# A change to a kernel

A Trainium2 kernel in raw Bass. Each change is traced through the code before it is run; then its result is given, and at the end why.

## The inputs

From the reference program:

~~~python
D_MODEL = 1024
BATCH = 1
SEQ = 512
DEPTH = 1
CHUNK = 64
QBLK = 128
N_HEADS_A = 4
HEAD_DIM_A = 64
V_DIM_A = 2 * HEAD_DIM_A
ATTN_WIDTH = N_HEADS_A * V_DIM_A
CONV_WIDTH = D_MODEL // 2
CONV_K = 31
N_REL_BUCKETS = 32
REL_MAX_DIST = 128
N_GROUPS = 8
EXPERTS_PER_GROUP = 8
N_EXPERTS = N_GROUPS * EXPERTS_PER_GROUP
TOP_K = 2
D_EXPERT = D_MODEL // 2
MOE_BLK = 128
EPS = 1e-6
Q_COLS = N_HEADS_A * 2 * HEAD_DIM_A
K_COLS = N_HEADS_A * 2 * HEAD_DIM_A
V_COLS = ATTN_WIDTH
GLU_COLS = 2 * CONV_WIDTH
GATE_COLS = 2 * D_MODEL
IN_COLS = Q_COLS + K_COLS + V_COLS + GLU_COLS + GATE_COLS
kernel_name = "hybrid_diffattn_conformer_hmoe_block"
_drawn_inputs = setup_inputs
def setup_inputs(seed: int = 0) -> dict:
    key = jax.random.key(seed)
    ks = jax.random.split(key, 26)
    def nrm(k, shape, scale):
        return jax.random.normal(k, shape, jnp.float32) * scale
    L, D = DEPTH, D_MODEL
    return {
        "x": nrm(ks[0], (BATCH, SEQ, D), 1.0),
        "w_in": nrm(ks[1], (L, D, IN_COLS), D ** -0.5),
        "lambda_q1": nrm(ks[2], (L, HEAD_DIM_A), 0.1),
        "lambda_k1": nrm(ks[3], (L, HEAD_DIM_A), 0.1),
        "lambda_q2": nrm(ks[4], (L, HEAD_DIM_A), 0.1),
        "lambda_k2": nrm(ks[5], (L, HEAD_DIM_A), 0.1),
        "g_subln": 1.0 + nrm(ks[6], (L, V_DIM_A), 0.02),
        "rel_bias": nrm(ks[7], (N_REL_BUCKETS, N_HEADS_A), 0.2),
        "w_attn_up": nrm(ks[8], (L, ATTN_WIDTH, D), ATTN_WIDTH ** -0.5),
        "w_dw": nrm(ks[9], (L, CONV_K, CONV_WIDTH), CONV_K ** -0.5),
        "b_dw": nrm(ks[10], (L, CONV_WIDTH), 0.02),
        "g_conv_ln": 1.0 + nrm(ks[11], (L, CONV_WIDTH), 0.02),
        "b_conv_ln": nrm(ks[12], (L, CONV_WIDTH), 0.02),
        "w_conv_pw2": nrm(ks[13], (L, CONV_WIDTH, D), CONV_WIDTH ** -0.5),
        "b_conv_pw2": nrm(ks[14], (L, D), 0.02),
        "w_out": nrm(ks[15], (L, D, D), D ** -0.5),
        "g_mix": 1.0 + nrm(ks[16], (L, D), 0.02),
        "g_ffn": 1.0 + nrm(ks[17], (L, D), 0.02),
        "w_router_group": nrm(ks[18], (L, D, N_GROUPS), D ** -0.5),
        "b_router_group": nrm(ks[19], (L, N_GROUPS), 0.01),
        "w_router_expert": nrm(ks[20], (L, D, N_EXPERTS), D ** -0.5),
        "b_router_expert": nrm(ks[21], (L, N_EXPERTS), 0.01),
        "w_exp_gate": nrm(ks[22], (L, N_EXPERTS, D, D_EXPERT), D ** -0.5),
        "w_exp_up": nrm(ks[23], (L, N_EXPERTS, D, D_EXPERT), D ** -0.5),
        "w_exp_down": nrm(ks[24], (L, N_EXPERTS, D_EXPERT, D), D_EXPERT ** -0.5),
        "g_final": 1.0 + nrm(ks[25], (D,), 0.02),
    }
def setup_inputs(seed=0):
    import zlib
    import numpy as np
    out = dict(_drawn_inputs(seed))
    spreads = {}
    factors = {'g_subln': 10.534,
     'g_conv_ln': 13.082,
     'b_conv_ln': 13.62,
     'b_conv_pw2': 10.194,
     'b_router_group': 25.118,
     'b_router_expert': 30.363,
     'g_final': 7.924,
     'lambda_k2': 2.728,
     'g_ffn': 5.582}
    for name, (base, spread) in spreads.items():
        noise = np.random.default_rng([zlib.crc32(name.encode()), seed]).standard_normal(out[name].shape)
        drawn = base * np.exp(spread * noise) if base else spread * noise
        out[name] = __import__('jax').numpy.asarray(drawn.astype(out[name].dtype))
    for name, factor in factors.items():
        out[name] = (out[name] * factor).astype(out[name].dtype)
    return out
~~~

## The kernel

This version passes the check below. Parts that the changes do not touch are left out, as marked.

~~~python
import math
from contextlib import ExitStack
import numpy as np
import concourse.bass as bass
from concourse import mybir
F32 = mybir.dt.float32
I32 = mybir.dt.int32
U32 = mybir.dt.uint32
F32R = mybir.dt.float32r
ALU = mybir.AluOpType
ACT = mybir.ActivationFunctionType
X = mybir.AxisListType.X
P = 128
SEQ, D = 512, 1024
T = SEQ // P
KD = D // P
CHUNK = 64
HEADS, HD, VD = 4, 64, 128
CW = 512
KC = CW // P
TAPS = 31
# ... lines 22 to 25 left out
DE = 512
BLK = 64
AHEAD = 2
# ... lines 29 to 31 left out
WORK = 64 + 2 * SEQ * KD + BLK * KD
NW = 512
# ... lines 34 to 40 left out
VEC, NVEC = {}, 0
# ... lines 42 to 44 left out
CONST = {}
# ... lines 46 to 81 left out
def plan():
# ... lines 83 to 85 left out
    tiles += [("q", m) for m in range(HEADS)] + [("k", m) for m in range(HEADS)]
# ... lines 87 to 93 left out
    tiles += [("yc", 0), ("yc", 1)] + [("oT", h) for h in range(HEADS)]
    for m in range(KD):
        tiles += [("yc", m + 2)] * (m < KD - 2) + [("ya", m)]
    for t in range(T):
        tiles += [("out", 2 * t), ("out", 2 * t + 1)]
        if t:
            tiles += [("hT", 2 * t - 2), ("hT", 2 * t - 1)]
    tiles += [("hT", 2 * T - 2), ("hT", 2 * T - 1)]
# ... lines 102 to 113 stand in the diff
              ("gate", 4 * int(name[1]) + j) if name[0] == "g" and name[1:].isdigit() else (name, j)
              for name, j in PIECES]
BY_SCALAR = 24
def place_user(n):
    if PIECES[n][0] == "v" or n < 4:
        return None
    return PIECE_TILE[n - 8 if PIECES[n][0] == "g0" else n - 4]
def conv_groups():
    done, groups = [0] * KC, []
# ... lines 123 to 135 left out
def block_kernel(nc, a, out):
    def ap(name):
        return a[name]
    y_dram = nc.dram_tensor("expert_rows", [4 * SEQ, D // 2], F32, kind="Internal").ap()
    bias_dram = nc.dram_tensor("bias_rows", [HEADS, 5 * P], F32, kind="Internal").ap()
    with ExitStack() as ctx:
        def sb(name, shape, dt=F32):
            return ctx.enter_context(nc.sbuf_tensor("sb_" + name, shape, dt))
        def overlaid(name, shape):
            with nc.sbuf_tensor("sb_" + name + "_r", shape, F32R) as rounded:
                pass
            return sb(name, shape), rounded
        def ps(name, shape):
            return ctx.enter_context(nc.psum_tensor("ps_" + name, shape, F32))
        def sem(name):
            return ctx.enter_context(nc.semaphore(name))
        consts = sb("consts", [P, NCONST])
# ... lines 153 to 160 stand in the diff
        pad = work[:, 6144:6144 + KC * (SEQ + TAPS - 1)].rearrange("p (c s) -> p c s", s=SEQ + TAPS - 1)
        hTs = work[:, 128:128 + KD * (2 * SEQ + BLK)]
        g_ffn = sb("g_ffn", [P, D])
        small = sb("small", [P, 512])
        rows29 = sb("rows29", [NVEC, P])
        taps_row = sb("taps_row", [TAPS, CW])
        rb_sb = sb("rb_sb", [BUCKETS, HEADS])
        lam_in = sb("lam_in", [P, 4, HD])
        w_r = sb("w_r", [P, KD, GROUPS + NE])
        b_r = sb("b_r", [P, GROUPS + NE])
        vec = sb("vec", [P, NVEC])
        taps = sb("taps", [P, KC, TAPS])
        def const(name, rows=P):
            at, w = CONST[name]
            return consts[0:rows, at:at + w]
        ident = const("ident")
        ring = weights[:, 6:12, :, :].rearrange("p (r a) b c -> p r (a b) c", r=NRING)
        ring_r = weights_r[:, 6:12, :, :].rearrange("p (r a) b c -> p r (a b) c", r=NRING)
        dense = weights[:, 0:6, :, :].rearrange("p a b c -> p (a b c)")
        dense_r = weights_r[:, 0:6, :, :].rearrange("p a b c -> p (a b c)")
        gates = dense[:, 0:16 * SEQ].rearrange("p (m s) -> p m s", s=SEQ)
        w_high = {name: ring_r[:, 2, :, :] for name in CHUNKS[:9]}
        w_high["v"] = dense_r[:, 8 * SEQ:16 * SEQ].rearrange("p (c n) -> p c n", n=NW)
        def high_of(n):
            at = (n % 4) * P
            return w_high[PIECES[n][0]][:, :, at:at + P]
        qT = dense[:, 16 * SEQ:20 * SEQ].rearrange("p (m s) -> p m s", s=SEQ)
        kT = dense[:, 20 * SEQ:24 * SEQ].rearrange("p (m s) -> p m s", s=SEQ)
        w_low = {name: ring_r[:, PLACE[name], :, :] for name in CHUNKS[:9]}
        hT_low = x_r[:, :, :].rearrange("p t d -> p (t d)").rearrange("p (c s) -> p c s", s=SEQ)
        xn = dense[:, 0:T * D].rearrange("p (t d) -> p t d", t=T)
        sig_b = scratch[:, 0:2048].rearrange("p (m s) -> p m s", s=SEQ)
        s_sb = scratch[:, 0:2048].rearrange("p (b m s) -> p b m s", b=2, m=2)
# ... lines 194 to 200 stand in the diff
        rows_sb = scratch[:, 768:1280]
        hTb = scratch[:, 1280:1792].rearrange("p (c s) -> p c s", s=P)
        gsig = scratch[:, 2048:2304]
        act = scratch[:, 2304:2560]
        act_jf = act.rearrange("p (f j) -> p j f", j=2)
        actT = scratch[:, 2560:2816].rearrange("p (c s) -> p c s", s=P)
        y_sb = scratch[:, 2816:3840].rearrange("p (b s) -> p b s", b=2)
        g_fin = g_ffn
        def h2T(t):
            return scratch[:, t * D:(t + 1) * D].rearrange("p (c s) -> p c s", s=P)
        spare = [work[:, 1152:8320], 0]
        def temp(*shape, rows=P):
# ... lines 213 to 241 left out
        ps_oT = ps("oT", [P, P])
# ... lines 243 to 248 left out
        in_ring = [sem(f"in_ring{i}") for i in range(NRING)]
        in_router = sem("in_router")
        bias_out, in_strip = sem("bias_out"), sem("in_strip")
        tile_done = sem("tile_done")
        bank_out = [sem(f"bank_out{i}") for i in range(NBANK)]
        link_v = sem("link_v")
        link_s = sem("link_s")
        x_sq, x_rms, xn_ready = sem("x_sq"), sem("x_rms"), sem("xn_ready")
        tick_set = sem("tick_set")
# ... lines 258 to 263 stand in the diff
        scores_done = sem("scores_done")
        max_ready, exp_ready = sem("max_ready"), sem("exp_ready")
        a_ready, aT_done, aT_ready = sem("a_ready"), sem("aT_done"), sem("aT_ready")
# ... lines 267 to 269 left out
        ln_ready, u_ready = sem("ln_ready"), sem("u_ready")
        gate_ready, merged = sem("gate_ready"), sem("merged")
        x2_sq, x2_rms = sem("x2_sq"), sem("x2_rms")
        h2_ready = sem("h2_ready")
        logits_done, g_exp_in, g_exp = sem("logits_done"), sem("g_exp_in"), sem("g_exp")
        e_exp_in, e_exp = sem("e_exp_in"), sem("e_exp")
        hot_ready, count_done, rank_done = sem("hot_ready"), sem("count_done"), sem("rank_done")
# ... lines 277 to 282 stand in the diff
        hTb_done, hTb_ready = sem("hTb_done"), sem("hTb_ready")
        gsig_ready, act_ready = sem("gsig_ready"), sem("act_ready")
        actT_done, actT_ready = sem("actT_done"), sem("actT_ready")
# ... lines 286 to 299 left out
        lam_dot, lam_e, neg_lam, gsub = cols(2), cols(2), cols(1), cols(1)
# ... lines 301 to 308 left out
        start_i = sb("start_i", [1, MAXB], I32)
        slots = sb("slots", [P, MAXB])
        idx = sb("idx", [P, 2], U32)
        tick = sb("tick", [1, 3])
        osq_junk = sb("osq_junk", [P, 2, P])
        sq2 = sb("sq2", [P, 2, SEQ])
        ln = sb("ln", [P, SEQ])
# ... lines 316 to 318 left out
        chunk_src = {
            "glu_b": w_in[:, :, OG + CW:OG + 2 * CW], "glu_a": w_in[:, :, OG:OG + CW],
            "q": w_in[:, :, OQ:OQ + NW], "k": w_in[:, :, OK:OK + NW], "v": w_in[:, :, OV:OV + NW],
        }
        for j in range(4):
# ... lines 324 to 330 stand in the diff
            if isinstance(b, int):
                return slice(6 * (b % 2) + i, 6 * (b % 2) + i + n)
            return bass.ds(6 * (b & 1) + i, n)
        def chunk(name):
            i = PLACE[name]
            if name in ("up", "pw2"):
                return ring[:, i, :, :].rearrange("p (c h) n -> p c (h n)", c=KC)
            return ring[:, i, :, :]
        def chunk_ready(eng, name):
            before = [c for c in CHUNKS[:CHUNKS.index(name)] if PLACE[c] == PLACE[name]]
            eng.wait_ge(in_ring[PLACE[name]], 16 * (len(before) + 1))
        def tile_ready(eng, kind, m):
            eng.wait_ge(tile_done, AT[kind, m] + 1)
        def copied(kind, m):
            return bank_out[AT[kind, m] % NBANK]
        def tile_out(eng, kind, m):
            eng.wait_ge(copied(kind, m), AT[kind, m] // NBANK + 1)
        def bank_of(kind, m):
            return bank[AT[kind, m] % NBANK]
        STEPS = HEADS * T
        block = ctx.enter_context(nc.Block())
        @block.sync
        def _(sp):
            for t in range(T):
                sp.dma_start(x[:, t, :], ap("x")[0, t * P:(t + 1) * P, :]).then_inc(in_x[t], 16)
            sp.wait_ge(in_const, 16)
            sp.wait_ge(in_small, 16 * (len(VEC_ROWS) + 2))
            for n, name in enumerate(CHUNKS):
# ... lines 359 to 361 left out
                elif before:
                    tile_ready(sp, *LAST_TILE[before[-1]])
                if name in ("up", "pw2"):
                    src = ap("w_attn_up" if name == "up" else "w_conv_pw2")[0].rearrange("(c p) n -> p c n", p=P)
                    sp.dma_start(chunk(name), src).then_inc(in_ring[PLACE[name]], 16)
                else:
                    sp.dma_start(chunk(name), chunk_src[name]).then_inc(in_ring[PLACE[name]], 16)
                if name == "q":
                    sp.dma_start(g_ffn[:, :], ap("g_ffn")[0].partition_broadcast(P)).then_inc(in_router, 16)
                    sp.dma_start(b_r[:, 0:GROUPS], ap("b_router_group")[0].partition_broadcast(P)).then_inc(in_router, 16)
                    sp.dma_start(b_r[:, GROUPS:], ap("b_router_expert")[0].partition_broadcast(P)).then_inc(in_router, 16)
                    sp.dma_start(w_r[:, :, 0:GROUPS],
                                 ap("w_router_group")[0].rearrange("(p c) n -> p c n", c=KD)).then_inc(in_router, 16)
                    sp.dma_start(w_r[:, :, GROUPS:],
                                 ap("w_router_expert")[0].rearrange("(p c) n -> p c n", c=KD)).then_inc(in_router, 16)
# ... lines 377 to 405 stand in the diff
            with sp.Fori(0, nblk) as i:
                e = sp.value_load(small_i[0:1, bass.ds(i, 1)], min_val=0, max_val=NE - 1)
                for third in range(3):
                    if third == 0:
# ... lines 410 to 419 stand in the diff
                dst = dense[:, t * 2048:(t + 1) * 2048]
                sp.dma_start(dst, y_dram[4 * t * P:4 * (t + 1) * P, :].rearrange("(p r) n -> p (r n)", r=4))\
                    .then_inc(in_y[t], 16)
            for t in range(T):
                sp.wait_ge(fin_ready, t + 1)
                sp.dma_start(out[0, t * P:(t + 1) * P, :], x[:, t, :]).then_inc(out_done, 16)
            sp.wait_ge(out_done, 16 * T)
        @block.gpsimd
        def _(pool):
            pool.memset(pad[:, :, 0:TAPS - 1], 0.0).then_inc(pad_zero, 1)
            pool.memset(hTs[:, 2 * SEQ * KD:], 0.0).then_inc(pad_zero, 1)
            pool.memset(tick[:, 0:2], 0.0).then_inc(tick_set, 1)
            pool.wait_ge(tick_set, 1)
            def split(n):
                name, j = PIECES[n]
                raw = chunk(name)[:, :, j * P:(j + 1) * P]
                high = high_of(n)
                if n < BY_SCALAR:
                    pool.wait_ge(high_s, n + 1)
                else:
                    chunk_ready(pool, name)
                    tile_ready(pool, *place_user(n))
                    pool.tensor_copy(high, raw).then_inc(high_g, 1)
                    pool.wait_ge(high_g, n + 1 - BY_SCALAR)
                pool.tensor_tensor(w_low[name][:, :, j * P:(j + 1) * P], raw, high.bitcast(F32), ALU.subtract).then_inc(w_split, 1)
            for n in range(len(PIECES)):
                split(n)
                if n == 2:
                    pool.wait_ge(rb_ready, 2)
                    pool.dma_start(bias_dram, scratch[0:HEADS, 0:5 * P]).then_inc(bias_out, 16)
                if n == 3:
                    pool.wait_ge(bias_out, 16)
                    for h in range(HEADS):
                        row = bias_dram[h, 0:SEQ]
# ... lines 454 to 459 stand in the diff
                pool.wait_ge(tick_set, b + 1)
                pool.tensor_tensor(tick[:, 1:2], tick[:, 0:1], tick[:, 0:1], ALU.mult).then_inc(tick_set, 1)
                pool.indirect_dma_start(
                    out=y_dram, out_offset=bass.IndirectOffsetOnAxis(ap=idx[:, parity:parity + 1], axis=0),
                    in_=y_sb[:, parity, :], in_offset=None, bounds_check=4 * SEQ - 1,
                    oob_is_err=False).then_inc(y_out[parity], 16)
            def release(b, parity, count):
                pool.wait_ge(y_out[parity], 16 * count)
                if not (isinstance(b, int) and b == 0):
# ... lines 469 to 483 left out
        def _(act_e):
# ... lines 485 to 490 left out
            at = 0
            for name, rows in VEC_ROWS:
                src = {"g_mix": "g_mix", "b_pw2": "b_conv_pw2", "b_dw": "b_dw", "g_ln": "g_conv_ln",
                       "b_ln": "b_conv_ln", "g_sub": "g_subln"}[name]
                act_e.dma_start(rows29[at:at + rows, :], ap(src)[0].rearrange("(r p) -> r p", p=P)).then_inc(in_small, 16)
# ... lines 496 to 505 left out
            act_e.activation(scratch[0:HEADS, 0:512], ps_s[0:HEADS, 0, :], ACT.Copy).then_inc(rb_ready, 1)
            act_e.activation(scratch[0:HEADS, 512:640], ps_s[0:HEADS, 1, 0:P], ACT.Copy).then_inc(rb_ready, 1)
            def high_part(n):
# ... lines 509 to 512 left out
                act_e.activation(high_of(n), chunk(name)[:, :, j * P:(j + 1) * P], ACT.Copy).then_inc(high_s, 1)
            act_e.wait_ge(vec_ready, 1)
            for c in range(KD):
                tile_ready(act_e, "xT", c)
                act_e.activation(hT[:, c, :], bank_of("xT", c)[:, :], ACT.Copy,
                                 scale=vec[:, VEC["g_mix"] + c:VEC["g_mix"] + c + 1]).then_inc(hT_high, 1)
# ... lines 519 to 523 left out
            for n, (name, m) in enumerate(GLU):
                if name == "glu_b":
                    tile_ready(act_e, "glu_b", m)
                    act_e.activation(sig_b[:, m, :], bank_of("glu_b", m)[:, :], ACT.Sigmoid)\
                        .then_inc(copied("glu_b", m), 1)
# ... lines 529 to 536 left out
            for m in range(HEADS):
                tile_ready(act_e, "k", m)
                act_e.activation(kT[:, m, :], bank_of("k", m)[:, :], ACT.Copy).then_inc(copied("k", m), 1)
                for n in range(16, 20) if m == 0 else ():
                    high_part(n)
            for t in range(T):
                tile_ready(act_e, "v", t)
                act_e.activation(v_sb[:, t, :], bank_of("v", t)[:, :], ACT.Copy).then_inc(copied("v", t), 1)
# ... lines 545 to 554 left out
            def copy_aT(s):
# ... lines 556 to 559 left out
                act_e.activation(aT[:, s % 2, 0:n], ps_t[:, 0:n], ACT.Copy).then_inc(aT_ready, 1)
            def keep_o(s):
                act_e.wait_ge(o_done, s + 1)
                act_e.activation(o_raw[:, s, :], ps_o[:, 0:P], ACT.Copy).then_inc(o_copied, 1)
                if s >= 2:
                    act_e.wait_ge(o_sq, s - 1)
                act_e.activation(osq_junk[:, s % 2, :], ps_o[:, 0:P], ACT.Square,
                                 scale=VD ** -0.5, accum_out=osq[:, s:s + 1]).then_inc(o_sq, 1)
            for s in range(STEPS + 1):
# ... lines 569 to 572 left out
                if s == STEPS - 1:
                    for c in range(KC):
                        act_e.wait_ge(ln_ready, c + 1)
                        act_e.activation(conv[:, c, :], conv[:, c, :], ACT.Silu,
                                         scale=vec[:, VEC["g_ln"] + c:VEC["g_ln"] + c + 1],
                                         bias=vec[:, VEC["b_ln"] + c:VEC["b_ln"] + c + 1]).then_inc(u_ready, 1)
                if s < STEPS:
                    tile_ready(act_e, "gate", s)
                    act_e.activation(gates[:, s, :], bank_of("gate", s)[:, :], ACT.Copy).then_inc(copied("gate", s), 1)
                if s == 7:
                    for c in range(KC):
# ... lines 584 to 586 left out
                        act_e.activation(sq2[:, c % 2, :], conv[:, c, :], ACT.Square, scale=CW ** -0.5)\
                            .then_inc(sq_ready, 1)
                if s == 9:
                    tile_ready(act_e, "var", 0)
                    act_e.activation(ln[:, :], bank_of("var", 0)[:, :], ACT.Sqrt, bias=eps_col)\
                        .then_inc(copied("var", 0), 1)
                if s >= 1:
# ... lines 594 to 603 stand in the diff
                                 ACT.Copy).then_inc(copied("hT", 2 * t + 1), 1)
            for t in range(T):
                tile_out(act_e, "out", 2 * t)
                tile_out(act_e, "out", 2 * t + 1)
                act_e.activation(h2[:, t, :], x[:, t, :], ACT.Square, scale=D ** -0.5,
# ... lines 609 to 642 left out
        def _(dve):
# ... lines 644 to 668 left out
            for c in range(KD):
                dve.wait_ge(hT_high, c + 1)
                dve.scalar_tensor_tensor(out=hT_low[:, c, :], in0=bank_of("xT", c)[:, :],
                                         scalar=vec[:, VEC["g_mix"] + c:VEC["g_mix"] + c + 1], in1=hT[:, c, :].bitcast(F32),
                                         op0=ALU.mult, op1=ALU.subtract).then_inc(copied("xT", c), 1)
            dve.wait_ge(in_bcast, 64)
            for j in range(2):
                dve.tensor_tensor_reduce(out=lam_in[:, 2 * j, :], in0=lam_in[:, 2 * j, :], in1=lam_in[:, 2 * j + 1, :],
                                         scale=1.0, scalar=0.0, op0=ALU.mult, op1=ALU.add,
                                         accum_out=lam_dot[:, j:j + 1]).then_inc(lam_sum, 1)
            def conv_products(group):
                for k, c in group:
                    if k:
                        dst = conv[:, c, :] if k == TAPS - 1 else conv_sum[c]
# ... lines 683 to 686 left out
                        tile_out(dve, "glu_a", c)
# ... lines 688 to 692 left out
            for m in range(KC):
                tile_ready(dve, "glu_a", m)
                tile_out(dve, "glu_b", m)
                dve.tensor_tensor(pad[:, m, TAPS - 1:], bank_of("glu_a", m)[:, :], sig_b[:, m, :], ALU.mult)\
                    .then_inc(copied("glu_a", m), 1)
                if m < KC - 1:
                    conv_products(CONV[m])
            for h in range(HEADS):
                tile_ready(dve, "strip", h)
                dst = bank_of("strip", h)
# ... lines 703 to 711 left out
            def add_bias(s):
                h, i = s // T, s % T
                n = P * (i + 1)
                dve.wait_ge(scores_done, s + 1)
# ... lines 716 to 733 left out
            def norm_o():
                dve.wait_ge(exp_ready, 2 * STEPS)
                link(dve.reciprocal(esum_rec, esum.rearrange("p (s m) -> p s m", m=2)[:, :, 0]))
                dve.wait_ge(o_sq, STEPS)
# ... lines 738 to 741 left out
                link(dve.tensor_tensor(orstd, orstd, esum_rec, ALU.mult))
                dve.wait_ge(o_copied, STEPS)
                for s in range(STEPS):
# ... lines 745 to 752 stand in the diff
                combine(s)
                if s == 6:
                    tile_ready(dve, "mean", 0)
                    dve.tensor_scalar(ln[:, :], bank_of("mean", 0)[:, :], -1.0 / CW, None, ALU.mult)\
                        .then_inc(copied("mean", 0), 1)
                    tile_out(dve, "mean", 0)
                    for c in range(KC):
                        dve.tensor_tensor(conv[:, c, :], conv[:, c, :], ln[:, :], ALU.add).then_inc(xc_ready, 1)
# ... lines 761 to 763 left out
                if 10 <= s < 10 + KC:
                    c = s - 10
                    dve.wait_ge(sq_ready, c + 1)
                    dve.tensor_tensor(conv[:, c, :], conv[:, c, :], ln[:, :], ALU.mult).then_inc(ln_ready, 1)
            norm_o()
            def gate_conv(m):
                dve.wait_ge(gate_ready, 2 * m + 1)
                tile_ready(dve, "yc", m)
# ... lines 772 to 777 stand in the diff
                copy_oT(h)
            for m in range(KD):
                if m < KD - 2:
                    gate_conv(m + 2)
                dve.wait_ge(gate_ready, 2 * m + 2)
                tile_ready(dve, "ya", m)
                dve.tensor_tensor(gates[:, m, :], bank_of("ya", m)[:, :], gates[:, m, :], ALU.mult)\
                    .then_inc(copied("ya", m), 1)
# ... lines 786 to 791 stand in the diff
                    .then_inc(copied("hT", 2 * t), 1)
            dve.wait_ge(in_router, 16 * 5)
            for t in range(T):
                dve.wait_ge(in_x[t], 32)
                for half in range(2):
                    tile_ready(dve, "out", 2 * t + half)
                    xs = x[:, t, half * NW:(half + 1) * NW]
                    dve.tensor_tensor(xs, xs, bank_of("out", 2 * t + half)[:, :], ALU.add)\
                        .then_inc(copied("out", 2 * t + half), 1)
# ... lines 801 to 823 left out
            dve.tensor_tensor(g_e, logits[:, :, 0:GROUPS], over(gbest, EPG), ALU.subtract).then_inc(g_exp_in, 1)
# ... lines 825 to 831 left out
            dve.tensor_tensor(d_e, m2, m1, ALU.subtract).then_inc(e_exp_in, 1)
# ... lines 833 to 908 left out
                link(dve.scalar_tensor_tensor(out=slots[:, :], in0=ps_slots[:, 0:MAXB], scalar=const("half"),
                                              in1=slots[:, :], op0=ALU.add, op1=ALU.add))
# ... lines 911 to 1016 left out
        def _(pe):
            mm = pe.matmul
            def open_tile(kind, m):
                n = AT[kind, m]
                if n >= NBANK:
                    pe.wait_ge(bank_out[n % NBANK], n // NBANK)
                return bank[n % NBANK]
            def columns(kind, m, name, j, src):
                dst = open_tile(kind, m)
                w = chunk(name)
                k = src.shape[1]
                for c in range(k):
                    last = mm(dst[:, :], w[:, c, j * P:(j + 1) * P], src[:, c, :], start=c == 0, stop=c == k - 1)
                last.then_inc(tile_done, 1)
            def split_columns(kind, m, n):
                dst = open_tile(kind, m)
                name, j = PIECES[n]
                pe.wait_ge(w_split, n + 1)
                low, high = w_low[name][:, :, j * P:(j + 1) * P], high_of(n)
# ... lines 1036 to 1040 left out
                last.then_inc(tile_done, 1)
            pe.wait_ge(in_const, 16)
            pe.wait_ge(in_small, 16 * (len(VEC_ROWS) + 2))
            dst = open_tile("vec", 0)
# ... lines 1045 to 1048 left out
            last.then_inc(tile_done, 1)
            at, w = CONST["bucket"]
# ... lines 1051 to 1054 left out
            for c in range(KD):
                dst = open_tile("xT", c)
                for t in range(T):
                    last = pe.transpose(dst[:, t * P:(t + 1) * P], xn[:, t, c * P:(c + 1) * P], ident)
                last.then_inc(tile_done, 1)
# ... lines 1060 to 1063 left out
            pe.wait_ge(in_strip, 16 * HEADS)
            for h in range(HEADS):
                dst = open_tile("strip", h)
                mm(dst[:, :], const("flip"), strip[:, h, :], start=True, stop=True).then_inc(tile_done, 1)
# ... lines 1068 to 1071 left out
            for t in range(T):
                dst = open_tile("v", t)
# ... lines 1074 to 1077 left out
                last.then_inc(tile_done, 1)
            def scores(s):
# ... lines 1080 to 1084 left out
                else:
                    pe.wait_ge(conv_step, KC * TAPS)
# ... lines 1087 to 1090 left out
                last.then_inc(scores_done, 1)
# ... lines 1092 to 1108 left out
            for s in range(STEPS + 1):
# ... lines 1110 to 1114 left out
                if s == 5:
                    dst = open_tile("mean", 0)
                    for c in range(KC):
                        last = mm(dst[:, :], const("ones"), conv[:, c, :], start=c == 0, stop=c == KC - 1)
                    last.then_inc(tile_done, 1)
                if s == 8:
                    dst = open_tile("var", 0)
                    for c in range(KC):
                        pe.wait_ge(sq_ready, c + 1)
                        last = mm(dst[:, :], const("ones"), sq2[:, c % 2, :], start=c == 0, stop=c == KC - 1)
                        if c < KC - 1:
                            last.then_inc(var_step, 1)
                    last.then_inc(tile_done, 1)
                if s >= 1:
                    products(s - 1)
            pe.wait_ge(u_ready, KC)
            chunk_ready(pe, "pw2")
            columns("yc", 0, "pw2", 0, conv)
            columns("yc", 1, "pw2", 1, conv)
            for h in range(HEADS):
                dst = open_tile("oT", h)
                pe.wait_ge(on_ready, T * (h + 1))
# ... lines 1137 to 1150 stand in the diff
                for half in range(2):
                    dst = open_tile("hT", 2 * t + half)
                    for c in range(4):
                        last = pe.transpose(dst[:, c * P:(c + 1) * P], h2[:, t, (4 * half + c) * P:(4 * half + c + 1) * P],
                                            ident)
                    last.then_inc(tile_done, 1)
            def router(t):
                tile_out(pe, "hT", 2 * t)
                tile_out(pe, "hT", 2 * t + 1)
                for c in range(KD):
# ... lines 1161 to 1178 stand in the diff
                    router(t - 2)
            router(T - 2)
            transpose_h2(T - 1)
# ... lines 1182 to 1184 left out
            for t in range(T):
                last = mm(ps_t[0:NE, 0:1], hot_sum[:, t, :], ones[:, 0:1], start=t == 0, stop=t == T - 1)
            last.then_inc(count_done, 1)
            mm(ps_o[:, 0:T * NE], before, hot_sum.rearrange("p t e -> p (t e)"), start=True, stop=False)
            for u in range(T - 1):
                last = mm(ps_o[:, (u + 1) * NE:T * NE].rearrange("p (t e) -> p t e", e=NE), ones,
# ... lines 1191 to 1196 left out
            mm(ps_t[0:1, 192:193], eblk, ones[0:NE, 0:1], start=True, stop=True).then_inc(start_done, 1)
            pe.wait_ge(table_in, 1)
            mm(ps_oT[0:1, 0:MAXB], ones[0:NE, 0:1], table_m, start=True, stop=True).then_inc(table_done, 1)
# ... lines 1200 to 1219 left out
            def rest_of_experts():
                pe.wait_ge(rest_ready, 1)
                mm(ps_oT[:, 0:NE], erest_b, before[0:NE, 0:NE], start=True, stop=True).then_inc(rest_done, 1)
            def start_rows():
                pe.wait_ge(starts_in, 1)
# ... lines 1225 to 1232 stand in the diff
                                  hTb[:, c, half * BLK:(half + 1) * BLK],
                                  weights[:, slice(6 * (parity % 2) + half, 6 * (parity % 2) + half + 3, 2), c, g * 256:(g + 1) * 256],
                                  start=half + c == 0, stop=half * c == 3)
                last.then_inc(gu_used, 1)
            def transpose_act(b):
                pe.wait_ge(act_ready, b + 1)
                for c in range(2):
                    last = pe.transpose(ps_actT[:, c * P:(c + 1) * P], act_jf[:, c, :], ident)
# ... lines 1241 to 1247 stand in the diff
                                  weights[:, place(parity, 4 + half), 2 * j + g, :],
                                  start=half + j == 0, stop=half * j == 1)
                if half:
# ... lines 1251 to 1313 left out
            pe.wait_ge(rows_ready, GATHERED + AHEAD + 2)
# ... lines 1315 to 1340 left out
~~~

## The check

Each version is built for the chip and then run in the instruction-level simulator with its race detector on. The run must end, and the outputs must be finite and agree with the reference within bounds. A version can fail by a data race, a semaphore race, a deadlock, NaN or inf, wrong values, a read of memory that it has not written, or a refusal by the build. The simulator fills memory that was never written with NaN and refuses most reads of bytes that still belong to an earlier tile.

## Change 1, to the kernel above

~~~diff
--- before.py
+++ after.py
@@ -102,12 +102,12 @@
     return tiles
 PLAN = plan()
 AT = {key: n for n, key in enumerate(PLAN)}
-CHUNKS = ["glu_b", "glu_a", "q", "k", "v", "g0", "g1", "g2", "g3", "pw2", "up", "o0", "o1"]
+CHUNKS = ["glu_b", "glu_a", "q", "k", "v", "g0", "g1", "g2", "g3", "pw2", "up", "o0"]
 LAST_TILE = {"glu_b": ("glu_b", 3), "glu_a": ("glu_a", 3), "q": ("q", 3), "k": ("k", 3), "v": ("v", 3),
              "g0": ("gate", 3), "g1": ("gate", 7), "g2": ("gate", 11), "g3": ("gate", 15),
-             "pw2": ("yc", KD - 1), "up": ("ya", KD - 1), "o0": ("out", 6), "o1": ("out", 7)}
+             "pw2": ("yc", KD - 1), "up": ("ya", KD - 1), "o0": ("out", 6)}
 PLACE = {"glu_b": 0, "glu_a": 1, "q": 0, "k": 1, "v": 0, "g0": 1, "g1": 0, "g2": 1, "g3": 0,
-         "pw2": 1, "up": 2, "o0": 0, "o1": 1}
+         "pw2": 1, "up": 2, "o0": 0}
 NRING = 3
 PIECES = GLU + [(name, j) for name in CHUNKS[2:9] for j in range(4)]
 PIECE_TILE = [("v", T - 1) if name == "v" else
@@ -153,8 +153,8 @@
         x, x_r = overlaid("x", [P, T, D])
         h2_sb, hT = overlaid("hT", [P, KD, SEQ])
         weights, weights_r = overlaid("weights", [P, 2 * 6, 4, DE])
-        scratch = sb("scratch", [P, 4096])
-        work = sb("work", [P, WORK + 64])
+        scratch, scratch_r = overlaid("scratch", [P, 4096])
+        work, work_r = overlaid("work", [P, WORK + 64])
         v_sb = work[:, 0:2048].rearrange("p (t n) -> p t n", n=CW)
         conv = work[:, 2048:4096].rearrange("p (c s) -> p c s", s=SEQ)
         strip = work[:, 4096:6144].rearrange("p (h s) -> p h s", s=SEQ)
@@ -194,7 +194,21 @@
         a_sb = scratch[:, 2048:3072].rearrange("p (b s) -> p b s", b=2)
         aT = scratch[:, 3072:4096].rearrange("p (b s) -> p b s", b=2)
         o_raw = work[:, 6144:6144 + HEADS * T * VD].rearrange("p (s v) -> p s v", v=VD)
-        oT = h2_sb[:, 0:HEADS, :]
+        gates_r = dense_r[:, 0:16 * SEQ].rearrange("p (m s) -> p m s", s=SEQ)
+        w_o1 = dense[:, 16 * SEQ:24 * SEQ].rearrange("p (c n) -> p c n", n=NW)
+        w_o1_low = dense_r[:, 16 * SEQ:24 * SEQ].rearrange("p (c n) -> p c n", n=NW)
+        u_hi = work_r[:, 4096:6144].rearrange("p (c s) -> p c s", s=SEQ)
+        u_lo = work_r[:, 0:2048].rearrange("p (c s) -> p c s", s=SEQ)
+        oT_hi, oT_lo = hT[:, 0:HEADS, :], hT[:, HEADS:2 * HEADS, :]
+        wide_high = {"pw2": x_r[:, :, :], "up": scratch_r[:, :].rearrange("p (c n) -> p c n", c=KC)}
+        wide_low = {name: ring_r[:, PLACE[name], :, :].rearrange("p (c h) n -> p c (h n)", c=KC) for name in ("pw2", "up")}
+        def out_high(half, c, n=1):
+            at = ((2048, 6144), (0, 4096))[half][c // 4] + c % 4 * NW
+            return work_r[:, at:at + n * NW].rearrange("p (c n) -> p c n", n=NW)
+        def out_weights(half):
+            return w_o1 if half else ring[:, PLACE["o0"], :, :]
+        def out_low(half):
+            return w_o1_low if half else ring_r[:, PLACE["o0"], :, :]
         h2 = h2_sb[:, :, :].rearrange("p c s -> p (c s)").rearrange("p (t d) -> p t d", t=T)
         onehot2 = scratch[:, 0:512].rearrange("p (t k s) -> p t k s", t=T, k=2)
         onehot = scratch[:, 512:768].rearrange("p (t s) -> p t s", t=T)
@@ -258,6 +272,10 @@
         eps_set, conv_step, var_step = sem("eps_set"), sem("conv_step"), sem("var_step")
         vec_ready, hT_high = sem("vec_ready"), sem("hT_high")
         high_s, high_g, w_split = sem("high_s"), sem("high_g"), sem("w_split")
+        u_high, u_low, oT_high = sem("u_high"), sem("u_low"), sem("oT_high")
+        pw2_high, pw2_low, up_high, up_low = sem("pw2_high"), sem("pw2_low"), sem("up_high"), sem("up_low")
+        out_w_high, out_w_low = sem("out_w_high"), sem("out_w_low")
+        m_high, m_low, in_o1 = sem("m_high"), sem("m_low"), sem("in_o1")
         rb_done, rb_ready = sem("rb_done"), sem("rb_ready")
         lam_sum, lam_exp = sem("lam_sum"), sem("lam_exp")
         pad_zero = sem("pad_zero")
@@ -277,6 +295,7 @@
         nblk_ready, start_done = sem("nblk_ready"), sem("start_done")
         table_in, table_done, slots_in, slots_done = sem("table_in"), sem("table_done"), sem("slots_in"), sem("slots_done")
         in_w = [sem(f"in_w{i}") for i in range(3)]
+        in_w1 = [sem(f"in_w1_{i}") for i in range(3)]
         place_free = sem("place_free")
         gu_used, down_used = sem("gu_used"), sem("down_used")
         hot_b, rows_done, rows_ready = sem("hot_b"), sem("rows_done"), sem("rows_ready")
@@ -324,7 +343,7 @@
             at = OG + 2 * CW + j * NW
             chunk_src[f"g{j}"] = w_in[:, :, at:at + NW]
         w_out = ap("w_out")[0].rearrange("(c p) n -> p c n", p=P)
-        chunk_src["o0"], chunk_src["o1"] = w_out[:, :, 0:NW], w_out[:, :, NW:D]
+        chunk_src["o0"] = w_out[:, :, 0:NW]
         def of_parity(b):
             return slice(b % 2, b % 2 + 1) if isinstance(b, int) else bass.ds(b & 1, 1)
         def place(b, i, n=1):
@@ -377,29 +396,27 @@
             wg = ap("w_exp_gate")[0].rearrange("e (p r) f -> e p (r f)", p=P)
             wu = ap("w_exp_up")[0].rearrange("e (p r) f -> e p (r f)", p=P)
             wd = ap("w_exp_down")[0].rearrange("e (h p j) n -> e p h (j n)", h=2, p=P)
-            def load_third(b, i, e):
+            def load_third(b, i, e, landed):
                 dst = weights[:, place(b, 2 * i, 2), :, :]
                 if i < 2:
                     sp.dma_start(dst.rearrange("p a c n -> p (a c n)"),
-                                 (wg, wu)[i][e].rearrange("e p n -> (e p) n")).then_inc(in_w[i], 16)
+                                 (wg, wu)[i][e].rearrange("e p n -> (e p) n")).then_inc(landed[i], 16)
                 else:
                     sp.dma_start(dst.rearrange("p a c n -> p a (c n)"),
-                                 wd[e].rearrange("e p h n -> (e p) h n")).then_inc(in_w[i], 16)
+                                 wd[e].rearrange("e p h n -> (e p) h n")).then_inc(landed[i], 16)
+            sp.wait_ge(scores_done, STEPS)
+            sp.dma_start(w_o1, w_out[:, :, NW:D]).then_inc(in_o1, 16)
+            zero, one = slice(0, 1), slice(1, 2)
+            tile_ready(sp, *LAST_TILE["pw2"])
             for t in range(T):
                 sp.dma_start(x[:, t, :], ap("x")[0, t * P:(t + 1) * P, :]).then_inc(in_x[t], 16)
-            zero, one = slice(0, 1), slice(1, 2)
-            sp.wait_ge(scores_done, STEPS)
-            load_third(0, 2, zero)
-            sp.wait_ge(merged, KD)
-            load_third(0, 1, zero)
+            load_third(1, 1, one, in_w1)
             tile_ready(sp, *LAST_TILE["up"])
-            sp.wait_ge(in_w[2], 16)
-            load_third(1, 2, one)
+            load_third(1, 2, one, in_w1)
             tile_ready(sp, "out", 2 * T - 1)
-            load_third(0, 0, zero)
-            for i in range(2):
-                sp.wait_ge(in_w[i], 16)
-                load_third(1, i, one)
+            for i in range(3):
+                load_third(0, i, zero, in_w)
+            load_third(1, 0, one, in_w1)
             sp.wait_ge(listed, 1)
             sp.dma_start(g_fin[:, :], ap("g_final").partition_broadcast(P)).then_inc(in_gfin, 16)
             nblk = sp.value_load(count_i[0:1, 0:1], min_val=MINLOOP, max_val=MAXB - AHEAD)
@@ -410,10 +427,10 @@
                         sp.wait_ge(gu_used, 2 * i + 2)
                     if third == 2:
                         sp.wait_ge(down_used, i + 1)
-                    sp.wait_ge(in_w[third], 16 * i + 32)
+                    sp.wait_ge(in_w[third], 16 * i + 16)
                     if third == 0:
                         sp.sem_inc(place_free, 1)
-                    load_third(i + AHEAD, third, bass.ds(e, 1))
+                    load_third(i + AHEAD, third, bass.ds(e, 1), in_w)
             sp.wait_ge(y_out[0], 16 * ((nblk + AHEAD + 1) // 2))
             sp.wait_ge(y_out[1], 16 * ((nblk + AHEAD) // 2))
             for t in range(T):
@@ -454,6 +471,33 @@
                         pool.dma_start(strip[:, h, :],
                                        bass.AP(tensor=row.tensor, offset=row.offset, ap=[[1, P], [1, SEQ]]))\
                             .then_inc(in_strip, 16)
+            def u_part(c):
+                pool.wait_ge(u_high, c + 1)
+                pool.tensor_tensor(u_lo[:, c, :], conv[:, c, :], u_hi[:, c, :].bitcast(F32), ALU.subtract).then_inc(u_low, 1)
+            def wide_part(name, j, high, n, low):
+                pool.wait_ge(high, n)
+                at = slice(j * P, (j + 1) * P)
+                pool.tensor_tensor(wide_low[name][:, :, at], wide_low[name][:, :, at].bitcast(F32), wide_high[name][:, :, at].bitcast(F32),
+                                   ALU.subtract).then_inc(low, 1)
+            def out_part(q):
+                half, c = q // 4, q % 4 * 2
+                pool.wait_ge(out_w_high, q + 1)
+                pool.tensor_tensor(out_low(half)[:, c:c + 2, :], out_low(half)[:, c:c + 2, :].bitcast(F32),
+                                   out_high(half, c, 2).bitcast(F32), ALU.subtract).then_inc(out_w_low, 1)
+            for c in range(KC):
+                u_part(c)
+            for m in range(2):
+                wide_part("pw2", m + 2, pw2_high, m + 1, pw2_low)
+                wide_part("up", m, up_high, m + 1, up_low)
+            for m in range(KD):
+                if m + 4 < KD:
+                    wide_part("pw2", m + 4, pw2_high, m + 3, pw2_low)
+                if m + 2 < KD:
+                    wide_part("up", m + 2, up_high, m + 3, up_low)
+                if m < 4:
+                    out_part(m)
+            for q in range(4, 8):
+                out_part(q)
             def scatter(b, parity):
                 pool.wait_ge(y_ready, b + 1)
                 pool.wait_ge(idx_ready, b + 1)
@@ -594,10 +638,54 @@
                     keep_o(s - 1)
             act_e.wait_ge(o_mean, 1)
             act_e.activation(orms, osq, ACT.Sqrt, bias=eps_col).then_inc(o_rms, 1)
-            for m in range(KD):
+            def sigmoids(m):
                 for g in (m + KD, m):
                     tile_out(act_e, "gate", g)
                     act_e.activation(gates[:, g, :], gates[:, g, :], ACT.Sigmoid).then_inc(gate_ready, 1)
+            def wide_high_part(name, j, high):
+                chunk_ready(act_e, name)
+                at = slice(j * P, (j + 1) * P)
+                act_e.activation(wide_high[name][:, :, at], chunk(name)[:, :, at], ACT.Copy).then_inc(high, 1)
+            def out_high_part(q):
+                half, c = q // 4, q % 4 * 2
+                if half:
+                    act_e.wait_ge(in_o1, 16)
+                    tile_ready(act_e, "yc", KD - 1)
+                else:
+                    chunk_ready(act_e, "o0")
+                    act_e.wait_ge(u_low, KC)
+                    tile_ready(act_e, "oT", HEADS - 1)
+                act_e.activation(out_high(half, c, 2), out_weights(half)[:, c:c + 2, :], ACT.Copy).then_inc(out_w_high, 1)
+            def merged_high(m):
+                act_e.wait_ge(merged, m + 1)
+                act_e.activation(gates_r[:, m + KD, :], gates[:, m, :], ACT.Copy).then_inc(m_high, 1)
+            for c in range(KC):
+                act_e.wait_ge(u_ready, c + 1)
+                act_e.activation(u_hi[:, c, :], conv[:, c, :], ACT.Copy).then_inc(u_high, 1)
+            sigmoids(0)
+            wide_high_part("pw2", 2, pw2_high)
+            wide_high_part("up", 0, up_high)
+            sigmoids(1)
+            for h in range(HEADS):
+                tile_ready(act_e, "oT", h)
+                act_e.activation(oT_hi[:, h, :], bank_of("oT", h)[:, :], ACT.Copy, scale=gsub).then_inc(oT_high, 1)
+            wide_high_part("pw2", 3, pw2_high)
+            wide_high_part("up", 1, up_high)
+            for m in range(KD):
+                if m + 2 < KD:
+                    sigmoids(m + 2)
+                if m + 4 < KD:
+                    wide_high_part("pw2", m + 4, pw2_high)
+                if m + 2 < KD:
+                    wide_high_part("up", m + 2, up_high)
+                if m < 4:
+                    out_high_part(m)
+                if m >= 1:
+                    merged_high(m - 1)
+                if m >= 6:
+                    out_high_part(2 * m - 8)
+                    out_high_part(2 * m - 7)
+            merged_high(KD - 1)
             def copy_h2T(t):
                 tile_ready(act_e, "hT", 2 * t + 1)
                 act_e.activation(h2T(t)[:, 4:8, :], bank_of("hT", 2 * t + 1)[:, :].rearrange("p (c s) -> p c s", s=P),
@@ -745,8 +833,9 @@
                     dve.tensor_scalar(o_raw[:, s, :], o_raw[:, s, :], orstd[:, s:s + 1], None, ALU.mult)\
                         .then_inc(on_ready, 1)
             def copy_oT(h):
-                tile_ready(dve, "oT", h)
-                dve.tensor_scalar(oT[:, h, :], bank_of("oT", h)[:, :], gsub, None, ALU.mult)\
+                dve.wait_ge(oT_high, h + 1)
+                dve.scalar_tensor_tensor(out=oT_lo[:, h, :], in0=bank_of("oT", h)[:, :], scalar=gsub,
+                                         in1=oT_hi[:, h, :].bitcast(F32), op0=ALU.mult, op1=ALU.subtract)\
                     .then_inc(copied("oT", h), 1)
             for s in range(STEPS):
                 add_bias(s)
@@ -772,6 +861,10 @@
                 dve.scalar_tensor_tensor(out=gates[:, m + KD, :], in0=bank_of("yc", m)[:, :],
                                          scalar=vec[:, VEC["b_pw2"] + m:VEC["b_pw2"] + m + 1],
                                          in1=gates[:, m + KD, :], op0=ALU.add, op1=ALU.mult).then_inc(copied("yc", m), 1)
+            def merged_low(m):
+                dve.wait_ge(m_high, m + 1)
+                dve.tensor_tensor(gates_r[:, m, :], gates[:, m, :], gates_r[:, m + KD, :].bitcast(F32), ALU.subtract)\
+                    .then_inc(m_low, 1)
             gate_conv(0)
             gate_conv(1)
             for h in range(HEADS):
@@ -786,6 +879,9 @@
                 tile_out(dve, "yc", m)
                 tile_out(dve, "ya", m)
                 dve.tensor_tensor(gates[:, m, :], gates[:, m, :], gates[:, m + KD, :], ALU.add).then_inc(merged, 1)
+                if m:
+                    merged_low(m - 1)
+            merged_low(KD - 1)
             def copy_h2T(t):
                 tile_ready(dve, "hT", 2 * t)
                 dve.tensor_copy(h2T(t)[:, 0:4, :], bank_of("hT", 2 * t)[:, :].rearrange("p (c s) -> p c s", s=P))\
@@ -1137,14 +1233,27 @@
                 for i in range(T):
                     last = pe.transpose(dst[:, i * P:(i + 1) * P], o_raw[:, T * h + i, :], ident)
                 last.then_inc(tile_done, 1)
-            chunk_ready(pe, "up")
+            def split_wide(kind, m, name, j, rows_high, rows_low, high, low, n, low_rows, n_rows):
+                dst = open_tile(kind, m)
+                at = slice(j * P, (j + 1) * P)
+                pe.wait_ge(high, n)
+                for c in range(KC):
+                    mm(dst[:, :], wide_high[name][:, c, at], rows_high[:, c, :], start=c == 0, stop=False)
+                pe.wait_ge(low, n)
+                for c in range(KC):
+                    mm(dst[:, :], wide_low[name][:, c, at], rows_high[:, c, :], start=False, stop=False)
+                pe.wait_ge(low_rows, n_rows)
+                for c in range(KC):
+                    last = mm(dst[:, :], wide_high[name][:, c, at], rows_low[:, c, :], start=False, stop=c == KC - 1)
+                last.then_inc(tile_done, 1)
+            pe.wait_ge(u_high, KC)
             for m in range(KD):
                 if m < KD - 2:
-                    columns("yc", m + 2, "pw2", m + 2, conv)
+                    split_wide("yc", m + 2, "pw2", m + 2, u_hi, u_lo, pw2_high, pw2_low, m + 1, u_low, KC)
                 if m == 0:
                     for h in range(HEADS):
                         tile_out(pe, "oT", h)
-                columns("ya", m, "up", m, oT)
+                split_wide("ya", m, "up", m, oT_hi, oT_lo, up_high, up_low, m + 1, oT_high, HEADS)
             NR = GROUPS + NE
             def transpose_h2(t):
                 pe.wait_ge(h2_ready, t + 1)
@@ -1161,18 +1270,26 @@
                     last = mm(ps_s[:, 0, t * NR:(t + 1) * NR], h2T(t)[:, c, :], w_r[:, c, :], start=c == 0, stop=c == KD - 1)
                 if t == T - 1:
                     last.then_inc(logits_done, 1)
-            chunk_ready(pe, "o0")
-            chunk_ready(pe, "o1")
+            def out_tile(t, half):
+                dst = open_tile("out", 2 * t + half)
+                rows = slice(t * P, (t + 1) * P)
+                pe.wait_ge(out_w_high, 4 * half + 4)
+                for c in range(KD):
+                    if t + half == 0:
+                        pe.wait_ge(m_high, c + 1)
+                    mm(dst[:, :], gates_r[:, KD + c, rows], out_high(half, c)[:, 0, :], start=c == 0, stop=False)
+                pe.wait_ge(out_w_low, 4 * half + 4)
+                for c in range(KD):
+                    mm(dst[:, :], gates_r[:, KD + c, rows], out_low(half)[:, c, :], start=False, stop=False)
+                for c in range(KD):
+                    if t + half == 0:
+                        pe.wait_ge(m_low, c + 1)
+                    last = mm(dst[:, :], gates_r[:, c, rows], out_high(half, c)[:, 0, :], start=False, stop=c == KD - 1)
+                last.then_inc(tile_done, 1)
             pe.wait_ge(in_router, 16 * 5)
             for t in range(T):
-                for half in range(2):
-                    dst = open_tile("out", 2 * t + half)
-                    w = chunk(f"o{half}")
-                    for c in range(KD):
-                        if t + half == 0:
-                            pe.wait_ge(merged, c + 1)
-                        last = mm(dst[:, :], gates[:, c, t * P:(t + 1) * P], w[:, c, :], start=c == 0, stop=c == KD - 1)
-                    last.then_inc(tile_done, 1)
+                out_tile(t, 0)
+                out_tile(t, 1)
                 if t:
                     transpose_h2(t - 1)
                 if t >= 2:
@@ -1225,8 +1342,12 @@
                 mm(ps_t[0:1, 256:256 + MAXB], ones[0:NE, 0:1], starts_m, start=True, stop=True).then_inc(starts_done, 1)
             def gate_up_half(b, parity, half):
                 if half == 0:
-                    pe.wait_ge(in_w[0], 16 * b + 16)
-                    pe.wait_ge(in_w[1], 16 * b + 16)
+                    if isinstance(b, int):
+                        pe.wait_ge((in_w, in_w1)[b][0], 16)
+                        pe.wait_ge((in_w, in_w1)[b][1], 16)
+                    else:
+                        pe.wait_ge(in_w[0], 16 * b)
+                        pe.wait_ge(in_w[1], 16 * b)
                 for c in range(4):
                     for g in range(2):
                         last = mm(ps_gu[g * BLK:(g + 1) * BLK, :].rearrange("p (a n) -> p a n", a=2),
@@ -1241,7 +1362,10 @@
                 last.then_inc(actT_done, 1)
             def down_half(b, parity, half):
                 if half == 0:
-                    pe.wait_ge(in_w[2], 16 * b + 16)
+                    if isinstance(b, int):
+                        pe.wait_ge((in_w, in_w1)[b][2], 16)
+                    else:
+                        pe.wait_ge(in_w[2], 16 * b)
                 for j in range(2):
                     for g in range(2):
                         last = mm(ps_y[g * BLK:(g + 1) * BLK, :], actT[:, j, half * BLK:(half + 1) * BLK],
~~~

### Trace

1. Hunks in order:
- `CHUNKS`, `LAST_TILE` and `PLACE` lose `o1`. `scratch` and `work` gain F32R twins.
- New views: `gates_r`, `w_o1`, `w_o1_low`, `u_hi`, `u_lo`, `oT_hi`, `oT_lo`, `wide_high`, `wide_low`, `out_high`, `out_weights`, `out_low`.
- 12 semaphores plus three `in_w1`.
- SP: `w_o1` load, later reload of `x`, expert loads reordered, loop wait changed from `16*i+32` to `16*i+16`.
- Pool: subtractions for the low parts. ScalarE: copies for the high parts, `oT_hi`, `merged_high`. DVE: `oT_lo`, `merged_low`.
- PE: `split_wide` and `out_tile`; block waits split between `in_w` and `in_w1`.

2. Addresses. `overlaid` frees the F32R tensor and then allocates the F32 one of equal size, so no space is added. `dense` has 6*4*512 = 12288 columns: `gates` 0..8191 (slices 0-3), `w_o1` 8192..12287 (slices 4, 5, formerly `qT`, `kT`). Ring place 0 is slices 6, 7; place 1 is 8, 9; place 2 is 10, 11. In `work`: `v_sb`/`u_lo` 0..2047, `conv` 2048..4095, `strip`/`u_hi` 4096..6143, `o_raw` 6144..8191. `out_high` half 0 takes `conv` and `o_raw`; half 1 takes `u_lo` and `u_hi`. Its pairs start at even c, so c and c+1 are adjacent. Pool's zeroed tail starts at 128+8192 = 8320, beyond all of these.

3. Can the `w_o1` DMA overtake a reader of `qT` or `kT`? SP runs `sp.wait_ge(scores_done, STEPS)`, incremented by the last matmul of each step, and matmuls complete in program order by the Trainium skill's TensorE page. Closed.

4. Is `x_r` free for `wide_high["pw2"]`? It held `hT_low`, last read by the gate 15 tile. ScalarE passed `tile_ready(act_e, "gate", s)` for s=15 before these copies. The reload of `x` waits for `("yc", 7)`. That tile waited for `pw2_low` >= 6, so Pool's reads of `x_r` are behind it too. DVE waits `in_x[t]` >= 32. Closed.

5. Is all of `scratch` free for the `up` high part? ScalarE's `keep_o(15)` waits `o_done` >= 16. Products 15 follow `aT_ready`, `aT_done` and `a_ready`, so `s_sb`, `a_sb` and `aT` have been consumed. `h2T(0)` overwrites it only after a `hT` tile, which PE issues after ya 7. Closed.

6. `u_hi` over `strip`: DVE's last `add_bias(15)` precedes the exponentials of step 15, which ScalarE has run by then. `u_lo` over `v_sb`: Pool waits `u_high`, issued after `o_done` 16. `u_hi` is read by Pool after `u_high` c+1 and by PE after `u_high` 4; `u_lo` is read after `u_low` 4. Closed.

7. Counts for `split_wide`. `pw2` pieces 2,3,4..7 raise `pw2_high` to 1,2,3..6; yc m+2 waits m+1, so m=0 piece 2 gets 1, m=3 piece 5 gets 4, m=5 piece 7 gets 6. `up` pieces 0,1,2..7 raise to 1..8; ya m waits m+1. Pool uses the same numbers and order. Tiles yc 0 and 1 read raw columns 0..255, which no in-place subtraction touches.

8. `oT_hi` and `oT_lo` cover `hT`, last read by gate 15. ScalarE reads the bank, then DVE waits `oT_high` h+1, reads it and increments `copied`. The two engines therefore do not meet in one bank. PE runs `tile_out(pe, "oT", h)` for all four before ya 0, covering `oT_lo` although `low_rows` is only `oT_high`. ScalarE now reads `gsub`. Its writer is left out. Any DVE write completed before the old DVE use at `copy_oT` and before `on_ready` is ordered through PE's oT tile; the printed lines show no contrary place.

9. Does `out_high` half 0 destroy live data? ScalarE waits `u_low` 4 (Pool finished `conv`) and `tile_ready(act_e, "oT", HEADS - 1)` (PE finished yc 0, yc 1 and all of `o_raw`). Half 1 waits `in_o1` 16 and yc 7, the last reader of `u_hi`/`u_lo`. Later `temp` tensors in `work[1152:8320]` matter as well: the routing values depend on `logits_done`, which follows out 7 in PE order. Whether some temp is initialised earlier is in omitted lines.

10. Merge. At m DVE adds into `gates[m]`, raising `merged` to m+1. ScalarE copies it to `gates_r[m+8]`, whose old value that add had read, then `m_high`. DVE's `merged_low` waits `m_high` and subtracts in place into `gates_r[m]`. PE reads 8+c after `m_high` c+1, and c after `m_low` c+1; later tiles inherit all eight. Closed.

11. Cycle check. DVE at m=0 needs `gate_ready` 5 for `gate_conv(2)`; ScalarE issues `sigmoids(2)` at m=0, before `merged_high(0)` at m=1. DVE at m=1 does add 1, then waits `m_high` 1; ScalarE at m=1 waits only `merged` 1. Middle trip m=3: DVE wants `gate_ready` 11 from `sigmoids(5)`, ScalarE trip 3, itself preceded only by `merged_high(1)` from trip 2. At m=6 ScalarE does `merged_high(5)` first (`merged` 6) and then waits for yc 7, which PE issues in its trip m=5 with `pw2_high` 6 from ScalarE trip 3. DVE's `merged_low(5)` needs `m_high` 6, already given. At m=7 `merged_high(6)` precedes pieces 6 and 7. Bank reuse during the oT tiles may need `gate_conv(0)` and `gate_conv(1)`; both sigmoid pairs precede ScalarE's first oT wait. Pool's `out_part(m)` follows the same order as ScalarE's. No cycle.

12. Output weights. `out_w_high` and `out_w_low` reach 4 after half 0 and 8 after half 1; PE waits `4*half+4`. Each low part is subtracted after its high copy read the raw bytes. `o0` is raw in place 0: the five earlier place-0 chunks make `chunk_ready` wait for 96, and SP loads it after gate 15. All matmul pairs are F32R with F32R, 512 moving columns. Pool operands are all in SBUF; of DVE's new ops, `oT_lo` has one PSUM tensor and one SBUF tensor, and `merged_low` has two SBUF tensors. Legal.

13. Expert loads. (1,1) writes slices 8, 9 after yc 7; (1,2) writes 10, 11 after ya 7; (0,0..2) write 0..5 and (1,0) writes 6, 7 after out 7, whose completion covers `gates_r`, `w_o1_low` and place 0. Closed.

14. Counts in the loop. Block 0 brings `in_w` to 16, block 1 brings `in_w1` to 16. At i=0 SP waits 16 and loads block 2, to 32; at i=1 waits 32 and loads block 3, to 48. At i=10 it waits 176 and loads block 12, to 192 = 16*12. PE waits `16*b`. One `in_w` DMA is in flight per third, which heeds the skill's DMA warning about two transfers sharing one semaphore. Slots of parity 1 at i=1 are protected by `gu_used` 4 and `down_used` 2. Could PE process block 1 with a register `b`, whose wait of 16 block 0 meets? The callers are omitted; the integer branch indexes exactly blocks 0 and 1, matching `AHEAD` = 2.

15. Numerics. Three of the four high/low products are kept and only low times low is dropped, the smallest term. High and low are each written as F32R, and accumulation opens with `start` only on the first matmul. No large error appears.

16. Weighing. No printed line fails. The riskiest new access is ScalarE's `out_high` over `u_hi`/`u_lo`, closed by `tile_ready(act_e, "yc", KD - 1)`. Remaining doubt is in omitted lines: early temps in `work`, the `gsub` writer, and the callers of `gate_up_half`. The forecast is that the version passes.

Verdict before the run: it passes the check (chance of passing: 80 in 100).

### Result

The version read memory that it had not written, or went out of bounds.

~~~text
RuntimeError: Attempt to read data for sbuf tensor sb_weights_r (id: 11) accessed memory that's potentially conflicting with
  - sb_weights (line 143, 
~~~

## Trying a fix

The message refuses a read made through `sb_weights_r` (id 11) because its bytes conflict with `sb_weights`; line 143 goes with `sb_weights`, and the text is cut there. The chunk DMAs write `pw2`, `up` and `o0` through `ring`, and `w_o1` through `dense`, all views of `sb_weights`. Change 1 made `wide_part` read those raw bytes as `wide_low[name][:, :, at].bitcast(F32)`, a view of `sb_weights_r`. A bitcast changes the dtype, not the tensor. `out_part` has the same slip with `out_low(half)`. The cut message does not say which instruction failed first; `wide_part` comes first in Pool's order. Each raw operand has to be read through its writer's tensor, as `split` does with `chunk(name)`, while the F32R output stays. Moving the DMAs to F32R would break ScalarE's raw reads.

~~~diff
--- before.py
+++ after.py
@@ -478,10 +478,10 @@
                 pool.wait_ge(high, n)
                 at = slice(j * P, (j + 1) * P)
-                pool.tensor_tensor(wide_low[name][:, :, at], wide_low[name][:, :, at].bitcast(F32), wide_high[name][:, :, at].bitcast(F32),
+                pool.tensor_tensor(wide_low[name][:, :, at], chunk(name)[:, :, at], wide_high[name][:, :, at].bitcast(F32),
                                    ALU.subtract).then_inc(low, 1)
             def out_part(q):
                 half, c = q // 4, q % 4 * 2
                 pool.wait_ge(out_w_high, q + 1)
-                pool.tensor_tensor(out_low(half)[:, c:c + 2, :], out_low(half)[:, c:c + 2, :].bitcast(F32),
+                pool.tensor_tensor(out_low(half)[:, c:c + 2, :], out_weights(half)[:, c:c + 2, :],
                                    out_high(half, c, 2).bitcast(F32), ALU.subtract).then_inc(out_w_low, 1)
             for c in range(KC):
~~~

Both subtractions now read raw weights through `sb_weights` and write the same bytes through `sb_weights_r`, which the passing `split` already does in place. Addresses, shapes, counts and space stay as they were. The other F32R reads printed, such as `gates_r[:, m + KD, :]`, `u_hi` and `oT_hi`, follow writes through the same tensor. The first stop may have hidden a later race, a premature `temp` in `work`, or a wrong wait in the expert blocks, so some doubt remains. Chance of passing: 80 in 100.

The patched version was refused by the build.

~~~text
DOES NOT COMPILE: (TensorTensor: I-351)Source Kernel "kernel:"File "kernel.py",line 485 [INTERNAL_ERROR] [NCC_IBIR228] State buffer allocation failed: total size of tensors that need to be allocated in state buffer to execute I-351 exceeds state buffer per-partition capacity.
Total accessed bytes per partition: 231944
Tensor details:
sb_weights: 98304 Bytes per Partition and total of: 12582912 Bytes in SB
sb_work_r: 35328 Bytes per Partition and total of: 4521984 Bytes in SB
sb_weights_r: 98304 Bytes per Partition and total of: 12582912 Bytes in SB
SB partition size: 229376
[cut]
~~~

### A second try, on top of the first

The run does not confirm the first cause, since the printed output is a build refusal; it shows that the patch fell short. It put `sb_weights` beside `sb_weights_r` in `out_part`, whose high operand is in `sb_work_r`. The build counts whole tensors and ignores the overlay: 98304 + 98304 + 35328 = 231936, printed as 231944, above 229376. In `wide_part` the third tensor is `x_r` or `scratch_r`, 16384 bytes each: 212992, which fits. A repair can keep the raw read on `sb_weights` and shrink a tensor. Change 1 introduced `work_r`, and its uses are `u_hi`, `u_lo` and `out_high`, each access inside one block of 2048 columns. Four F32R tensors of that width, at the same addresses, suffice. Splitting `weights_r` would risk unseen users.

~~~diff
--- before.py
+++ after.py
@@ -155,5 +155,7 @@
         weights, weights_r = overlaid("weights", [P, 2 * 6, 4, DE])
         scratch, scratch_r = overlaid("scratch", [P, 4096])
-        work, work_r = overlaid("work", [P, WORK + 64])
+        with ExitStack() as rounded_work:
+            work_r = [rounded_work.enter_context(nc.sbuf_tensor(f"sb_work_r{i}", [P, 2048], F32R)) for i in range(4)]
+        work = sb("work", [P, WORK + 64])
         v_sb = work[:, 0:2048].rearrange("p (t n) -> p t n", n=CW)
         conv = work[:, 2048:4096].rearrange("p (c s) -> p c s", s=SEQ)
@@ -198,12 +200,12 @@
         w_o1 = dense[:, 16 * SEQ:24 * SEQ].rearrange("p (c n) -> p c n", n=NW)
         w_o1_low = dense_r[:, 16 * SEQ:24 * SEQ].rearrange("p (c n) -> p c n", n=NW)
-        u_hi = work_r[:, 4096:6144].rearrange("p (c s) -> p c s", s=SEQ)
-        u_lo = work_r[:, 0:2048].rearrange("p (c s) -> p c s", s=SEQ)
+        u_hi = work_r[2][:, :].rearrange("p (c s) -> p c s", s=SEQ)
+        u_lo = work_r[0][:, :].rearrange("p (c s) -> p c s", s=SEQ)
         oT_hi, oT_lo = hT[:, 0:HEADS, :], hT[:, HEADS:2 * HEADS, :]
         wide_high = {"pw2": x_r[:, :, :], "up": scratch_r[:, :].rearrange("p (c n) -> p c n", c=KC)}
         wide_low = {name: ring_r[:, PLACE[name], :, :].rearrange("p (c h) n -> p c (h n)", c=KC) for name in ("pw2", "up")}
         def out_high(half, c, n=1):
-            at = ((2048, 6144), (0, 4096))[half][c // 4] + c % 4 * NW
-            return work_r[:, at:at + n * NW].rearrange("p (c n) -> p c n", n=NW)
+            part, at = ((1, 3), (0, 2))[half][c // 4], c % 4 * NW
+            return work_r[part][:, at:at + n * NW].rearrange("p (c n) -> p c n", n=NW)
         def out_weights(half):
             return w_o1 if half else ring[:, PLACE["o0"], :, :]
~~~

`out_part` now names 98304 + 98304 + 8192 = 204800 bytes, under 229376. The four tensors are freed before `work` is allocated, so they add no space and should start at its columns 0, 2048, 4096 and 6144. Pairs never cross a block. The new risk is allocator padding between them, unlikely at 8192 bytes each. A race, or the early temps in `work`, may still hide behind the two refusals. Chance of passing: 78 in 100.

The patched version passed the check.

The pass bears out both causes: the mismatched reads and the build's whole-tensor count. No chip ran it. Addresses, data and order are as in the failing version, so the patch only quiets the check and gives up nothing of the change. The first forecast's "space stay as they were" was false for that count: `out_part` gained 98304 bytes. No run tested the `wide_part` hunk alone. That `weights_r` has unseen users was a guess at left-out lines.

## Why change 1 failed

The rule is read from the message and from the check's words "refuses most reads of bytes that still belong to an earlier tile": for most reads, bytes may be read only through the tensor that last wrote them. The passing kernel's `split` kept to it: `raw = chunk(name)[...]` carries the DMA's tensor, and its reads of `high` follow a write under that same name.

The second rule comes from the build's refusal: the tensors that one instruction names are summed at full size, overlaid ones twice, and must fit one SBUF partition. Before the first try, `out_part` did not name `sb_weights`.

On a chip the addresses and FP32 bits are the same, and `pw2_high`, `up_high` or `out_w_high` follows the landed DMA. By the code, only the checker objects; a chip was not run.

The trace in hindsight. Step 12 went wrong in its closing "Legal." Its sentence "Each low part is subtracted after its high copy read the raw bytes" is true, but it settles the order of events and not the tensor name of Pool's own read. Step 7 compared semaphore counts for `pw2` and `up`, and the columns that yc 0 and 1 read, but not tensor names. The printed `split`, with `raw` taken from `chunk(name)`, showed the safe form.

Step 16's "No printed line fails" is therefore false. The recounted numbers of steps 11, 12 and 14 hold: `gate_ready` 11, `chunk_ready` 96 for `o0`, and 176 then 192 for `in_w`. They do not bear on this failure.

Step 2's "no space is added" holds for allocation. The build's count per instruction is another sum, and it passed the limit only when the first try added `sb_weights` to `out_part`. In the patched version the four narrow tensors keep it under.

To carry over. When a change reads bytes that overlaid SBUF tensors share, in place or not, check for each source operand that it uses the name through which those bytes were last written. A `bitcast` does not change that name. Then add up the full sizes of all tensors that the instruction names, overlaid ones included, against one partition's capacity.
